# A change to a kernel

A Trainium2 kernel in raw Bass. Each change is traced through the code before it is run; then its result is given, and at the end why.

## The inputs

From the reference program:

~~~python
D_MODEL = 1024
BATCH = 1
SEQ = 256
DEPTH = 2
GRID_W = 64
CTX_LEN = 256
HEAD_DIM = 64
ROPE_THETA = 10000.0
Q_BLOCK = 128
MLA_HEADS = 8
MLA_Q_RANK = 256
MLA_KV_RANK = 128
MLA_NOPE = 64
MLA_ROPE = 32
MLA_V = 64
SWA_HEADS = 8
SWA_KV_HEADS = 2
SWA_GROUP = SWA_HEADS // SWA_KV_HEADS
WINDOW = 128
DIFF_HEADS = D_MODEL // (2 * HEAD_DIM)
D_FF = 2816
ALPHA = (2 * DEPTH) ** 0.25
BETA = (8 * DEPTH) ** -0.25
LN_EPS = 1e-5
RMS_EPS = 1e-6
NEG_INF = -1e30
N_EVEN = (DEPTH + 1) // 2
N_ODD = DEPTH // 2
EVEN_Q_SIZES = (MLA_Q_RANK, SWA_HEADS * HEAD_DIM)
EVEN_KV_SIZES = (MLA_KV_RANK, MLA_ROPE, SWA_KV_HEADS * HEAD_DIM, SWA_KV_HEADS * HEAD_DIM)
EVEN_Q_COLS = sum(EVEN_Q_SIZES)
EVEN_IN = EVEN_Q_COLS + sum(EVEN_KV_SIZES)
EVEN_OUT = MLA_HEADS * MLA_V + SWA_HEADS * HEAD_DIM
DIFF_QK_COLS = DIFF_HEADS * 2 * HEAD_DIM
ODD_IN = 3 * DIFF_QK_COLS
ODD_OUT = DIFF_HEADS * 2 * HEAD_DIM
DEPTH_2 = 1
D_MIX = 2 * D_MODEL
D_SSD = D_MIX // 2
D_SC = D_MIX - D_SSD
CHUNK = 128
def setup_inputs(seed=0):
    out = dict(first_inputs(seed))
    for name, value in second_inputs(seed + 1).items():
        if name != "x":
            out[name + "_2"] = value
    return out
def setup_inputs(seed=0):
    import zlib
    import numpy as np
    out = dict(_drawn_inputs(seed))
    spreads = {}
    factors = {'b_mod': 4.126,
     'ffn_conv_b': 6.977,
     'mla_q_norm': 8.0,
     'mla_w_qb': 3.184,
     'mla_kv_norm': 8.0,
     'swa_sink': 8.0,
     'diff_lam_q1': 3.116,
     'diff_lam_k2': 5.614,
     'diff_subln_g': 35.689,
     'sc_norm_2': 3.288,
     'norm_ffn_2': 2.896,
     'router_group_b_2': 33.216,
     'router_expert_b_2': 3.875,
     'norm_final_2': 22.785}
    for name, (base, spread) in spreads.items():
        noise = np.random.default_rng([zlib.crc32(name.encode()), seed]).standard_normal(out[name].shape)
        drawn = base * np.exp(spread * noise) if base else spread * noise
        out[name] = __import__('jax').numpy.asarray(drawn.astype(out[name].dtype))
    for name, factor in factors.items():
        out[name] = (out[name] * factor).astype(out[name].dtype)
    return out
~~~

## The kernel

This version passes the check below. Parts that the changes do not touch are left out, as marked.

~~~python
import math
from contextlib import ExitStack, nullcontext
import numpy as np
import concourse.bass as bass
from concourse import mybir
F32 = mybir.dt.float32
F32R = mybir.dt.float32r
ALU = mybir.AluOpType
ACT = mybir.ActivationFunctionType
AX = mybir.AxisListType
D = 1024
F = 2816
NF = F // 128
S = 256
NT = 272
TOFF = [0, 16, 144]
# ... lines 17 to 25 left out
NL = 256
NQ = NL // 4
LATENT = slice(NT - NL, NT)
# ... lines 29 to 271 left out
        self.engine, self.count = engine, {}
    def up(self, name, *key):
        signal = name.split(".")[0]
        assert self.home.setdefault(signal, self.engine) == self.engine, name
        n = self.count[signal] = self.count.get(signal, 0) + 1
        assert self.value.setdefault((name,) + key, n) == n, (name, key)
        return (self.final[signal] if self.final else None), 1
# ... lines 279 to 284 left out
        self.of = {}
# ... lines 286 to 289 left out
        self.of[key] = self.order.pop(0)
        return self.of[key], self.freed.get(self.of[key])
    def give(self, bank, *mark):
        self.order.append(bank)
        self.freed[bank] = mark
# ... lines 295 to 304 left out
def build(nc, wts, xin, meta, vecs, conds, csts, gains, out):
# ... lines 306 to 308 left out
    index = {key: n for n, (key, _) in enumerate(plan)}
    with ExitStack() as ctx:
# ... lines 311 to 347 left out
        ps = ctx.enter_context(nc.psum_tensor("ps", [128, 8, 512], F32))
# ... lines 349 to 355 left out
        marks, banks, over_banks, chosen = Marks(), Banks(), Banks(), {}
        up, at = marks.up, marks.at
# ... lines 358 to 361 left out
        def B(*key):
            return ps[:, banks.of[key], :]
        def bank(e, *key):
            b, freed = banks.take(*key)
            if freed:
                e.wait_ge(*at(*freed))
            return b
# ... lines 369 to 410 left out
        def act_high(e, n, ahead=3):
            for i in range(high_at[0], min(n + ahead, len(plan))):
                high_at[0] = i + 1
                if whole[i]:
                    continue
                e.wait_ge(*landed(i))
                if turn[i] >= SPLITS:
                    e.wait_ge(*at("used", chunk_of_turn[turn[i] - SPLITS]))
                e.activation(split_parts(i)[0], raw(i), ACT.Copy).then_inc(*up("high", i))
        def dve_low(e, n, ahead=2):
            short = plan[n][0][0] == "gu" and n + 1 < len(plan) and plan[n + 1][0][0] == "mod"
            for i in range(low_at[0], min(n + (3 if short else ahead), len(plan))):
                low_at[0] = i + 1
                if whole[i]:
                    continue
                hi, lo = split_parts(i)
                e.wait_ge(*at("high", i))
                e.tensor_tensor(lo, raw(i), hi.bitcast(F32), ALU.subtract).then_inc(*up("low", i))
# ... lines 429 to 499 left out
        def act_mod(e, l, c):
# ... lines 501 to 503 left out
            if k == 7:
# ... lines 505 to 507 left out
                e.activation(mrow[:, :], B("mod", l, g), ACT.Copy).then_inc(*up("mrow", l, g))
# ... lines 509 to 539 left out
        def act_block_mod(e, f):
# ... lines 541 to 543 left out
            e.activation(mrow[:, 256 * (f % 2):256 * (f % 2) + 256], B("modc", f)[:, 0:256],
                         ACT.Copy).then_inc(*up("mrow", "block", f))
# ... lines 546 to 604 left out
        def pe_last_moments(e, N):
            tag, b = N.tag, [banks.of["moment", N.tag, i] for i in range(2)]
            e.wait_ge(*at("y", tag, 7))
            pe_sums(e, b[0], "o1024", X[:, 7, 0:N.n], N.q, False, True).then_inc(*up("moments.first", tag, 7))
# ... lines 609 to 628 left out
        def act_shift(e, N):
            e.wait_ge(*at("moments.shift_sums", N.tag))
            e.activation(N.SH, B("shift_sums", N.tag)[:, 0:N.q], ACT.Copy).then_inc(*up("shift_row", N.tag))
# ... lines 632 to 650 left out
        def act_norm(e, N, y, full=True):
            tag, n = N.tag, N.n
            e.wait_ge(*at("variance", tag))
            e.activation(N.VR, N.VR, ACT.Sqrt, bias=EPS5, scale=1.0).then_inc(*up("root.dev", tag))
# ... lines 655 to 658 left out
            for j in range(8):
# ... lines 660 to 663 left out
                for s, a, z in halves(n):
                    t = e.activation(hb[:, a:z], N.T8[:, j, a:z], ACT.Identity, scale=fold[:, s, j:j + 1],
                                     bias=fold[:, 2 + s, j:j + 1])
                t.then_inc(*up("input", tag, j))
                e.wait_ge(*at("input", tag, j))
                e.activation(H[0][:, j, :], hb, ACT.Copy).then_inc(*up("norm_high", tag, j))
        def act_residual(e, N, y, j, nx):
            e.activation(y[:, j, 0:nx], N.T8[:, j, 0:nx], ACT.Identity, scale=lnc[:, 0, j:j + 1],
                         bias=lnc[:, 1, j:j + 1]).then_inc(*up("residual", N.tag, j))
# ... lines 673 to 678 left out
        def dve_norm(e, N, y, full=True):
            tag, n, q = N.tag, N.n, N.q
            e.wait_ge(*at("moments.first", tag, 7))
# ... lines 682 to 834 left out
        def act_ffn(e, F_, put_off):
            l, n = F_.l, F_.n
            H2 = ffn_parts(n)
            for half in range(2):
                for i in range(HALF):
# ... lines 840 to 847 left out
                    e.activation(F_.T[:, z, :], B("gate", l, f)[:, 0:n], ACT.Identity, scale=V(f"cw{l}", 22 + f),
                                 bias=V(f"cb{l}", f)).then_inc(*up("middle", l, f))
# ... lines 850 to 858 left out
                    e.activation(H2[0][:, i, :], F_.SG[:, z, :], ACT.Copy).then_inc(*up("part_high", l, f))
# ... lines 860 to 887 left out
                    e.tensor_tensor(F_.SG[:, z, :], F_.SG[:, z, :], B("up", l, f)[:, 0:n],
                                    ALU.mult).then_inc(*up("gated", l, f))
# ... lines 890 to 1020 left out
        def act_keep(e, dst, m, name, done, n=512):
            e.wait_ge(*done)
            e.activation(dst, B(*name)[0:m, 0:n], ACT.Copy).then_inc(*up(*name))
# ... lines 1024 to 1033 left out
        def act_rms_root(e, name, dst):
            e.wait_ge(*at("sums", name))
            e.activation(dst, B("sums", name), ACT.Sqrt, bias=EPS6, scale=1.0).then_inc(*up("root", name))
# ... lines 1037 to 1043 left out
        def act_first_block(e, j):
# ... lines 1045 to 1048 left out
            e.activation(HT[:, j % 3, 256:512], X[:, j, 256:512], ACT.Identity, scale=modv[0][:, 8 + j, 1:2],
                         bias=modv[0][:, j, 1:2]).then_inc(*up("h_high.ctx", j))
            e.wait_ge(*at("h", j))
            e.wait_ge(*at("h_high.ctx", j))
            e.activation(HP[0][:, j, :], HT[:, j % 3, :], ACT.Copy).then_inc(*up("h_high", j))
        def act_inputs(e):
# ... lines 1055 to 1083 left out
            for j in range(8):
                e.activation(X[:, j, :], X[:, j, :], ACT.Copy, scale=ALPHA).then_inc(*up("residual", "x", j))
            act_keep(e, QS[:, 1, :], 128, ("kept.qs", 1), at("used", c[0]))
            e.wait_ge(*at("turned.vs"))
            e.activation(VS, B("turned.vs").rearrange("p (c m) -> p c m", c=4), ACT.Copy).then_inc(*up("vs_tokens"))
# ... lines 1089 to 1130 left out
        def act_keys(e, h):
            e.wait_ge(*at("key_tile", h))
            e.activation(KM[0:64, h % 4, :], B("keys", h)[0:64, :], ACT.Copy).then_inc(*up("keys", h))
# ... lines 1134 to 1140 left out
        def act_queries(e, h):
            e.wait_ge(*at("query_tile", h))
            e.activation(QM[0:96, h % 4, :], B("queries", h)[0:96, :], ACT.Copy).then_inc(*up("queries", h))
# ... lines 1144 to 1175 left out
        def act_heads(e):
            for k in range(4):
                e.wait_ge(*at("vm_tile", k))
                e.activation(VM[:, k, :], B("vm", k), ACT.Copy).then_inc(*up("vm", k))
# ... lines 1180 to 1290 left out
        def act_scores(e, j):
# ... lines 1292 to 1295 left out
            for s in range(2):
# ... lines 1297 to 1300 left out
                for q in range(query_tiles(j)):
                    t = e.activation(PA3[z][s][:, n * q:n * q + n], B("scores", j, s)[:, n * q:n * q + n], ACT.Exp,
                                     bias=column(nm, j, s, q), scale=sc, accum_out=column(sm, j, s, q))
                t.then_inc(*up("exp", j, s))
            if kind == "swa":
                e.activation(columns(es, j), columns(es, j), ACT.Exp).then_inc(*up("exp", j, 2))
# ... lines 1307 to 1330 left out
        def act_turn(e, j):
# ... lines 1332 to 1334 left out
            e.activation(PTA[:, j % 2, 1, :], B("turned_p", j, 1), ACT.Copy).then_inc(*up("p_act", j))
# ... lines 1336 to 1364 left out
        def act_values(e, j):
            if last_of_tile(j):
# ... lines 1367 to 1370 left out
                e.activation(OT, B("o", *out_key(j))[:, 0:256], ACT.Copy).then_inc(*up("o_copy", j))
# ... lines 1372 to 1375 left out
        def act_values_high(e, j):
            if last_of_tile(j):
                e.wait_ge(*at("o_unit", *out_key(j)))
                e.activation(out_block(0, j), OT, ACT.Copy).then_inc(*up("o_high", j))
# ... lines 1380 to 1420 left out
        def act_diff_inputs(e):
# ... lines 1422 to 1434 left out
            for i in range(4):
                n = index["din", 8 + i]
                act_high(e, n)
                for c in range(0, 4, 2):
                    e.wait_ge(*(at("used", n) if c else at("tile", "vd", i)))
                    e.activation(Vd[:, c:c + 2, 256 * i:256 * i + 256], B("vd", i, c).rearrange("p (c n) -> p c n", c=2),
                                 ACT.Copy).then_inc(*up("vd", i, c))
            for i in range(4):
                c = index["din", i]
                act_high(e, c)
                for m in range(2):
                    h = 2 * i + m
                    act_keep(e, Qd[:, h, :], 128, ("kept.qd", h), at("used", c) if m else at("tile", "kept.qd", h), 256)
                    if i == 0 and m == 0:
                        e.wait_ge(*at("lam.sums"))
                        e.activation(lm[:, 2:4], lm[:, 0:2], ACT.Exp).then_inc(*up("lam_exp"))
# ... lines 1451 to 1493 left out
        HEADS = (range(6), range(6, 8))
# ... lines 1495 to 1512 left out
        def pe_spread_weights(e, part):
            e.wait_ge(*at("diff_weighed.head", part))
# ... lines 1515 to 1521 left out
        def act_diff(e):
# ... lines 1523 to 1541 left out
            for h in range(8):
                e.wait_ge(*at("od_unit", h))
                e.activation(OD[0][:, h, :], Qd[:, h, :], ACT.Copy).then_inc(*up("od_high", h))
        def act_diff_turn(e, j):
            if j >= 2:
                e.wait_ge(*at("diff_values", j - 2))
            for qt in range(2):
                e.wait_ge(*at("diff_turned", j, qt))
                e.activation(*diff_turned(j, qt), ACT.Copy).then_inc(*up("diff_p", j, qt))
# ... lines 1551 to 1554 left out
        def dve_head_limit(e, part):
            w, z = part_of(weight, part), part_of(share[:, 0, :, :], part)
            e.scalar_tensor_tensor(out=w, in0=z, scalar=1e-6, in1=z, op0=ALU.mult,
                                   op1=ALU.mult).then_inc(*up("diff_weighed.limit", part))
            e.wait_ge(*at("head_sum", HEADS[part][-1]))
            e.wait_ge(*at("diff_weighed.limit", part))
            e.tensor_tensor(w, w, head_sums(part), ALU.add).then_inc(*up("diff_weighed.square", part))
        def act_head_root(e, part):
            w = part_of(weight, part)
            e.wait_ge(*at("diff_weighed.square", part))
            e.activation(w, w, ACT.Sqrt).then_inc(*up("root.head", part))
        def dve_head_weight(e, part):
            w = part_of(weight, part)
            e.wait_ge(*at("root.head", part))
            e.reciprocal(w, w).then_inc(*up("diff_weighed.head", part))
        def dve_diff(e):
            e.tensor_scalar(sg, V("subln"), 1.0 - LAM_INIT, None, ALU.mult).then_inc(*up("diff_weighed.gain"))
            for i in range(3, 11):
# ... lines 1573 to 1580 left out
                if i == 9:
                    dve_head_limit(e, 0)
                    dve_head_weight(e, 0)
                    dve_low(e, index["dout", 1], 1)
# ... lines 1585 to 1613 left out
        def act_diff_scores(e, j, qts=(0, 1)):
            c0, z = 4 * (j % 3), j % 3
            e.wait_ge(*at("diff_max.shift", j))
            for qt in qts:
                for a in range(2):
# ... lines 1619 to 1621 left out
                    e.activation(P3[z][:, qt, :] if a else PAD[:, z, qt, :], B("diff_scores", j, i), ACT.Exp,
                                 bias=nm[:, c0 + i:c0 + i + 1], scale=0.125,
# ... lines 1624 to 1655 left out
        def pe_head_sum(e, h):
            part = int(h >= HEADS[1][0])
            b = bank(e, "head_sums", part) if h == HEADS[part][0] else banks.of["head_sums", part]
# ... lines 1659 to 1663 left out
            if h == HEADS[part][-1]:
                banks.give(b, "diff_weighed.square", part)
# ... lines 1666 to 1672 left out
        YSP = tuple(t[:, :, LATENT] for t in YP)
        top[0] = 0
        ZS, XC, YC = area(8, NT), area(16, NT), area(8, NL)
# ... lines 1676 to 1679 left out
        EE = [EE3[:, z, :] for z in range(3)] + [cst[:, late:late + 656]]
# ... lines 1681 to 1683 left out
        CV = spare[:, 0:816].rearrange("p (a b) -> p a b", a=3)
        CG = spare[:, 816:1360].rearrange("p (a b) -> p a b", a=2)
        YS = XC[:, 8:16, LATENT]
# ... lines 1687 to 1690 left out
        def pe_stat(e, tag, j, sq, warm, x):
            e.wait_ge(*at("stat_square_act", tag, j))
            t = pe_sums(e, banks.of["stat", tag], "o1024", sq[:, j, :], NT // 4, j == 0, j == 7)
            if j == 7:
                t.then_inc(*up("stat", tag))
                banks.give(banks.of["stat", tag], "root.stat", tag)
# ... lines 1697 to 1703 left out
        def act_stat_root(e, tag):
            e.wait_ge(*at("stat", tag))
            e.activation(STAT_ROWS[tag], B("stat", tag)[:, 0:NT // 4], ACT.Sqrt, bias=EPS6,
                         scale=1.0).then_inc(*up("root.stat", tag))
# ... lines 1708 to 1728 left out
        def pe_token_turn(e, tag, n, row):
            b = bank(e, "tokens.turned", tag)
            e.wait_ge(*at("token.row", tag))
            for c in range(3):
                o, m = TOFF[c], TLEN[c]
# ... lines 1734 to 1754 left out
        def win_done(f):
            c = index["win", f // 2]
            return at("used", c) if f % 2 else at("tile", "win", f)
        def pe_win(e):
            bank(e, "stat", "mix")
            bs = [[bank(e, "win", 2 * i + m) for m in range(2)] for i in range(2)]
            w = split_parts(index["win", 0])[0]
# ... lines 1762 to 1765 left out
            four_tiles(e, [index["win", i] for i in range(2)], [[ps[:, b, 0:NT] for b in bi] for bi in bs], YP,
                       [("win", 0), ("win", 2)], ("u_low",))
            for i in range(12):
                c = index["win", i]
                if i > 1:
                    weights(e, c)
                for m in range(2):
                    f = 2 * i + m
                    if i > 1:
                        pe_win_tile(e, c, m, ("win", f))
                    banks.give(banks.of["win", f], *(("gate_z", f) if f < 8 else ("conv_x", f - 8, 2)))
# ... lines 1777 to 1780 left out
        def act_joined(e, j):
            e.activation(R[:, j, 16:NT], N11.T8[:, j, :], ACT.Identity, bias=V("ln2b1", j),
                         scale=1.0).then_inc(*up("residual", "n11", j))
        def act_win(e):
            e.wait_ge(*META)
            e.activation(ZS[:, :, 0:16], MT.rearrange("p (a b) -> p a b", a=8), ACT.Square)
            for j in range(8):
                e.wait_ge(*at("scaled", "n11", j))
                e.activation(ZS[:, j, 16:NT], N11.T8[:, j, :], ACT.Square, bias=V("ln2b1", j),
                             scale=1.0).then_inc(*up("stat_square_act", "mix", j))
# ... lines 1791 to 1793 left out
            e.activation(R[:, :, 0:16], MT.rearrange("p (a b) -> p a b", a=8), ACT.Copy).then_inc(*up("joined"))
            for j in range(2, 8):
                act_joined(e, j)
            for j in range(8):
                e.wait_ge(*at("normed", "mix", j))
                e.activation(YP[0][:, j, :], UB[:, j, :], ACT.Copy).then_inc(*up("u_high", j))
            for i in range(12):
                act_high(e, index["win", i])
                for f in (2 * i - 2, 2 * i - 1):
                    if f >= 0:
                        act_win_tile(e, f)
                if i == 2:
                    act_time(e)
        def act_win_tile(e, f):
            if f < 8:
                e.wait_ge(*win_done(f))
                e.activation(ZS[:, f, LATENT], B("win", f)[:, LATENT], ACT.Silu).then_inc(*up("gate_z", f))
                return
            x = f - 8
            z = x % 3
            e.wait_ge(*win_done(f))
            if x >= 3:
                e.wait_ge(*at("xc", x - 3))
            a = first_token(f)
            e.activation(CV[:, z, a:NT], B("win", f)[:, a:NT], ACT.Identity, scale=V("scw", 48 + x),
                         bias=V("scb", x)).then_inc(*up("conv_tap", x))
            e.wait_ge(*at("conv_x", x, 2))
            e.activation(XC[:, x, a:NT], CV[:, z, a:NT], ACT.Silu).then_inc(*up("xc", x))
        def dve_win_tile(e, f):
            if f < 8:
                return
            x = f - 8
            z = x % 3
            e.wait_ge(*at("conv_tap", x))
            o = first_token(f)
            for i, a in enumerate((2, 1, 0)):
                sft = 3 - a
                if i:
                    e.wait_ge(*at("conv_x", x, i - 1))
                e.scalar_tensor_tensor(out=CV[:, z, o + sft:NT], in0=B("win", f)[:, o:NT - sft],
                                       scalar=V("scw", 16 * a + x), in1=CV[:, z, o + sft:NT], op0=ALU.mult,
                                       op1=ALU.add).then_inc(*up("conv_x", x, i))
        def dve_win(e):
# ... lines 1837 to 1841 left out
            for i in range(12):
                dve_low(e, index["win", i])
                for f in (2 * i - 2, 2 * i - 1):
                    if f >= 0:
                        dve_win_tile(e, f)
# ... lines 1847 to 1850 left out
        def act_time(e):
# ... lines 1852 to 1854 left out
            e.activation(dab, dab, ACT.Exp, scale=-1.0).then_inc(*up("time", 1))
            e.activation(aex[:, 0:16], V("alog", 0, 16), ACT.Exp)
            e.wait_ge(*at("time", 1))
            e.activation(dtl, dab, ACT.Ln, bias=1.0, scale=1.0).then_inc(*up("time", 2))
        def dve_time(e):
            e.memset(dtr, 0.0).then_inc(*up("token.zero"))
            e.wait_ge(*at("tokens.turned", "dt"))
            e.wait_ge(*at("token.zero"))
            for c in range(3):
                n = TLEN[c]
                t = e.tensor_tensor(dtr[0:n, 16 * c:16 * c + 16], B("tokens.turned", "dt")[0:n, 16 * c:16 * c + 16],
                                    V("dtb", 0, 16)[0:n, :], ALU.add)
            t.then_inc(*up("token.sum", "dt"))
            e.wait_ge(*at("time", 2))
            e.scalar_tensor_tensor(out=dtt, in0=dtr, scalar=0.0, in1=dtl, op0=ALU.max, op1=ALU.add).then_inc(*up("token.step"))
            aeb = aex[:, 0:16].unsqueeze(1).to_broadcast([128, 3, 16])
            e.wait_ge(*at("token.step"))
            e.scalar_tensor_tensor(out=dA.rearrange("p (c h) -> p c h", c=3), in0=dtt.rearrange("p (c h) -> p c h", c=3),
                                   scalar=-1.0, in1=aeb, op0=ALU.mult, op1=ALU.mult).then_inc(*up("token.decay"))
        def act_sc_tile(e, f):
            x, part = divmod(f, 3)
            if part == 1:
                e.wait_ge(*win_done(24 + f))
                if x >= 2:
                    e.wait_ge(*at("sc_sum", x - 2))
                e.activation(CG[:, x % 2, 14:NT], B("win", 24 + f)[:, 14:NT], ACT.Copy).then_inc(*up("sc_gate", x))
            elif part == 2:
                e.wait_ge(*at("sc_out", x, 4))
                e.activation(CG[:, x % 2, LATENT], YC[:, x, :], ACT.Square).then_inc(*up("sc_square", x))
        def dve_sc_tile(e, f):
            x, part = divmod(f, 3)
            if part != 2:
                return
            z, zz = x % 3, x % 2
            wv = lambda a: V("shw", 8 * a + x)
            e.wait_ge(*at("sc_gate", x))
            e.wait_ge(*win_done(24 + f))
            e.tensor_tensor(CG[:, zz, 14:NT], CG[:, zz, 14:NT], B("win", 24 + f)[:, 14:NT],
                            ALU.mult).then_inc(*up("sc_out", x, 0))
            e.wait_ge(*at("sc_out", x, 0))
            if x == 0:
                e.wait_ge(*at("xc", 15))
            e.tensor_scalar(CV[:, z, LATENT], CG[:, zz, LATENT], wv(2), None, ALU.mult).then_inc(*up("sc_out", x, 1))
            e.wait_ge(*at("sc_out", x, 1))
            e.scalar_tensor_tensor(out=CV[:, z, LATENT], in0=CG[:, zz, 15:NT - 1], scalar=wv(1), in1=CV[:, z, LATENT],
                                   op0=ALU.mult, op1=ALU.add).then_inc(*up("sc_out", x, 2))
            e.wait_ge(*at("sc_out", x, 2))
            e.scalar_tensor_tensor(out=CV[:, z, LATENT], in0=CG[:, zz, 14:NT - 2], scalar=wv(0), in1=CV[:, z, LATENT],
                                   op0=ALU.mult, op1=ALU.add).then_inc(*up("sc_out", x, 3))
            e.wait_ge(*at("sc_out", x, 3))
            e.tensor_tensor(YC[:, x, :], CV[:, z, LATENT], B("win", 24 + f - 2)[:, LATENT],
                            ALU.mult).then_inc(*up("sc_out", x, 4))
        def pe_sc_sum(e, x, first, last):
            b = bank(e, "sc_sum", first) if x == first else banks.of["sc_sum", first]
            r = 2 * (x - first)
            e.wait_ge(*at("sc_square", x))
            t = pe_quarters(e, b, C("strip")[:, 14 - r:46 - r], CG[:, x % 2, LATENT], x == first, x == last)
            t.then_inc(*up("sc_sum", x))
            if x == last:
                banks.give(b, "root.sc", first)
        def pe_quarters(e, b, strip, x, start, stop):
            q = NQ
            for g in range(4):
                t = e.matmul(ps[32 * g:32 * g + 32, b, 0:q], strip, x[:, q * g:q * g + q], start=start, stop=stop)
            return t
        def act_sc_root(e, first, last):
            e.wait_ge(*at("sc_sum", last))
            if first:
                e.wait_ge(*at("spread.sc", 5))
            e.activation(sc_quarter, B("sc_sum", first)[:, 0:NQ], ACT.Sqrt, bias=EPS6,
                         scale=1.0).then_inc(*up("root.sc", first))
        def dve_sc_inverse(e, first):
            e.wait_ge(*at("root.sc", first))
            e.reciprocal(sc_quarter, sc_quarter).then_inc(*up("inverse.sc", first))
        def pe_sc_norm(e, first, last, of):
            e.wait_ge(*at("inverse.sc", of))
            q = NQ
            for x in range(first, last + 1):
                b = bank(e, "spread.sc", x)
                for g in range(4):
                    for h in range(2):
                        c = 32 * g + 2 * (x - of) + h
# ... lines 1937 to 1940 left out
        def act_sc_norm(e, first, last):
            for x in range(first, last + 1):
                e.wait_ge(*at("sc_unit", x))
                e.activation(YCP[0][:, x, :], YC[:, x, :], ACT.Copy).then_inc(*up("yc_high", x))
        def dve_sc_norm(e, first, last):
            def low(x):
                e.wait_ge(*at("yc_high", x))
                e.tensor_tensor(YCP[1][:, x, :], YC[:, x, :], YCP[0][:, x, :].bitcast(F32),
                                ALU.subtract).then_inc(*up("yc_low", x))
            for x in range(first, last + 1):
                e.wait_ge(*at("spread.sc", x))
                e.scalar_tensor_tensor(out=YC[:, x, :], in0=YC[:, x, :], scalar=V("shn", x), in1=B("spread.sc", x)[:, 0:NL],
                                       op0=ALU.mult, op1=ALU.mult).then_inc(*up("sc_unit", x))
                if x > first:
# ... lines 1955 to 1991 left out
        def pe_token_x(e, c):
            o, n = TOFF[c], TLEN[c]
            for a in range(2):
                b = bank(e, "cb.token_x", c, a)
                e.wait_ge(*at("xc", 4 * a + 3))
                for m in range(4):
                    t = e.transpose(ps[0:n, b, 128 * m:128 * m + 128], XC[:, 4 * a + m, o:o + n], ident)
                t.then_inc(*up("cb.token_x", c, a))
                banks.give(b, "xd", c, a)
        def dve_token_x(e, c):
            n = TLEN[c]
            for a in range(2):
                db = dtt[0:n, 16 * c + 8 * a:16 * c + 8 * a + 8].unsqueeze(2).to_broadcast([n, 8, 64])
                e.wait_ge(*at("cb.token_x", c, a))
                e.tensor_tensor(XD[0:n, c, 512 * a:512 * a + 512].rearrange("p (h q) -> p h q", h=8),
# ... lines 2007 to 2043 stand in the diff
            e.tensor_tensor(EZ[:, 272:656], EZ[:, 272:656], CBm[:, h // 4, 272:656],
                            ALU.mult).then_inc(*up("head_mixed", h))
        def pe_head_out(e, h):
            if h % 2 == 0:
                return
            x = h // 2
            b = bank(e, "y", x)
            pair = (h - 1, h)
            for i in pair:
                e.wait_ge(*at("head_mixed", i))
            if h == 1:
                e.wait_ge(*at("xd", 2, 1))
            for c, o, a, n in ((0, 16, 16, 256), (1, 16, 272, 256), (2, 144, 528, 128)):
                for i in pair:
                    r = 64 * (i % 2)
                    t = e.matmul(ps[r:r + 64, b, o:o + n], XD[0:TLEN[c], c, 64 * i:64 * i + 64],
                                 EE[i % 4][0:TLEN[c], a:a + n], start=c == 0, stop=c == 2)
# ... lines 2061 to 2067 left out
        def dve_head_out(e, h):
            if h % 2:
                x = h // 2
                e.wait_ge(*at("head_out", h))
                e.scalar_tensor_tensor(out=YS[:, x, :], in0=XC[:, x, LATENT], scalar=V("dskip", x),
                                       in1=B("y", x)[:, LATENT], op0=ALU.mult,
                                       op1=ALU.add).then_inc(*up("y_gated.skip", x))
                e.wait_ge(*at("y_gated.skip", x))
                e.tensor_tensor(YS[:, x, :], YS[:, x, :], ZS[:, x, LATENT], ALU.mult).then_inc(*up("y_gated", x))
        def act_head_out(e, h):
            if h % 2:
                x = h // 2
                e.wait_ge(*at("y_gated", x))
                e.activation(XC[:, x, LATENT], YS[:, x, :], ACT.Square).then_inc(*up("y_square", x))
        def pe_group_sum(e, x):
            g = x // 2
            e.wait_ge(*at("y_square", x))
            t = pe_quarters(e, banks.of["group_sums",], C("strip4")[:, 3 - g:35 - g], XC[:, x, LATENT], x == 0, x == 7)
            if x == 7:
                t.then_inc(*up("group_sums"))
                banks.give(banks.of["group_sums",], "root.group")
        def step_heads(i, decay, output):
            if i < 16:
                decay(i)
            if 0 <= i - 2 < 16:
                output(i - 2)
        def pe_scan(e, f):
# ... lines 2095 to 2098 left out
            elif f < 5:
# ... lines 2100 to 2102 left out
            else:
                step_heads(f - 5, lambda h: pe_head_decay(e, h), lambda h: pe_head_out(e, h))
# ... lines 2105 to 2107 left out
        def act_scan(e, f):
            if f == 20:
                act_sc_root(e, 0, 5)
            act_sc_tile(e, f)
            if f in (21, 22):
                act_sc_norm(e, 3 * f - 63, 3 * f - 61)
            if f >= 5:
                step_heads(f - 5, lambda h: act_head_decay(e, h), lambda h: act_head_out(e, h))
        def dve_scan(e, f):
            if f == 20:
                dve_sc_inverse(e, 0)
            dve_sc_tile(e, f)
            if f in (21, 22):
                dve_sc_norm(e, 3 * f - 63, 3 * f - 61)
            if f == 0:
                dve_decay_sums(e)
            elif f < 5:
                dve_group_cb(e, f - 1)
# ... lines 2126 to 2132 stand in the diff
                weights(e, c)
                for m in range(2):
                    f = 2 * i + m
                    x, part = divmod(f, 3)
                    pe_win_tile(e, c, m, ("win", 24 + f))
                    if f:
                        pe_scan(e, f - 1)
                    if part == 1:
                        banks.give(banks.of["win", 24 + f], "sc_gate", x)
                    elif part == 2:
                        banks.give(banks.of["win", 24 + f], "sc_out", x, 0)
# ... lines 2144 to 2167 stand in the diff
            e.activation(sd_root, B("group_sums")[:, 0:NQ], ACT.Sqrt, bias=EPS6, scale=1.0).then_inc(*up("root.group"))
            act_sc_root(e, 6, 7)
            act_sc_norm(e, 6, 7)
        def dve_last_tiles(e):
            e.wait_ge(*at("root.group"))
            e.reciprocal(sd_root, sd_root).then_inc(*up("inverse.group"))
            dve_sc_inverse(e, 6)
            dve_low(e, index["wout", 1, 1])
            dve_sc_norm(e, 6, 7)
        def pe_wout_tiles(e, half, i, order):
            c = index["wout", half, i]
            w = split_parts(c)
            for m, k in order:
                if i == 0 and m == 0:
                    e.wait_ge(*at("yc_low" if half else "ys_low", k))
                t = mm3(e, ps[:, banks.of["wout", half, 2 * i + m], 0:NL], w,
# ... lines 2184 to 2186 left out
        def pe_wout(e):
            early = [(m, k) for k in range(6) for m in range(2)]
            late = [(m, k) for m in range(2) for k in (6, 7)]
            for i in range(4):
# ... lines 2191 to 2204 left out
                for n in range(2) if i == 1 else (i,):
                    for m in range(2):
                        banks.give(banks.of["wout", 1, 2 * n + m], "mixed", 1, 2 * n + m)
# ... lines 2208 to 2210 left out
            for i in range(4):
                weights(e, index["wout", 0, i])
                for m in range(2):
# ... lines 2214 to 2216 left out
                    banks.give(banks.of["wout", 0, j], "mixed", 0, j)
# ... lines 2218 to 2220 left out
            for c in range(2):
                banks.give(banks.of["logits", c], "route.logits")
        GROUPS = (range(4), range(4, 6), range(6, 8))
        GROUP_OF = (0, 0, 0, 0, 1, 1, 2, 2)
        def pe_tokens(e, j):
# ... lines 2226 to 2231 left out
            for c in range(2):
                t = e.transpose(ps[:, banks.of["turned_r", c, g], o:o + 128], R[:, j, 16 + 128 * c:144 + 128 * c], ident)
                if j == GROUPS[g][-1]:
                    t.then_inc(*up("gather.turned_r", c, g))
                    banks.give(banks.of["turned_r", c, g], "gathered_dve.low", c, g)
            if j == 0:
                e.wait_ge(*at("mixed.router"))
            for c in range(2):
                t = e.matmul(ps[:, banks.of["logits", c], 0:20], R[:, j, 16 + 128 * c:144 + 128 * c], V("rw", 20 * j, 20),
# ... lines 2241 to 2247 left out
        def act_turned(e, g):
# ... lines 2249 to 2254 left out
            for c in range(2):
                e.activation(UT[0][:, c, group_columns(c, g)], turned(c, g), ACT.Copy).then_inc(*up("gathered_act.high", c, g))
            for c in range(2):
                e.activation(RT[:, c, group_columns(c, g)], turned(c, g), ACT.Copy).then_inc(*up("gathered_act.kept", c, g))
        def act_spread_root(e):
            e.wait_ge(*at("route.square"))
            e.activation(rstd, mean_square, ACT.Sqrt, bias=EPS6, scale=1.0 / D).then_inc(*up("root.tokens"))
# ... lines 2262 to 2276 left out
        def act_wout(e):
            for half in (1, 0):
                for i in range(4):
                    act_high(e, index["wout", half, i])
                    if half:
                        if i == 0:
                            act_last_tiles(e)
                        for x in (2 * i, 2 * i + 1):
                            e.wait_ge(*at("ys_unit", x))
                            e.activation(YSP[0][:, x, :], YS[:, x, :], ACT.Copy).then_inc(*up("ys_high", x))
                    elif i > 1:
                        act_turned(e, i - 2)
            act_turned(e, 2)
        def dve_wout(e):
# ... lines 2291 to 2293 left out
            for half in (1, 0):
                for i in range(4):
                    c = index["wout", half, i]
                    dve_low(e, c)
                    if half and i == 0:
                        dve_last_tiles(e)
                    for m in range(2):
                        j = 2 * i + m
                        e.wait_ge(*(at("used", c) if m else at("tile", "wout", half, i)))
                        e.tensor_tensor(R[:, j, LATENT], R[:, j, LATENT], B("wout", half, j)[:, 0:NL],
# ... lines 2304 to 2313 left out
                    elif i > 1:
# ... lines 2315 to 2425 left out
        def dve_weights(e):
            gl = lg[:, :, 0:4]
            e.tensor_reduce(gm, gl, AX.X, ALU.max).then_inc(*up("route", "group_most"))
            e.scalar_tensor_tensor(out=by_group(h1), in0=beaten[:, :, 1:5, :], scalar=0.5, in1=chosen_group(), op0=ALU.is_lt,
                                   op1=ALU.mult).then_inc(*up("route", "first"))
            e.wait_ge(*at("route", "group_most"))
            e.tensor_tensor(ew, gl, over(gm), ALU.subtract).then_inc(*up("route", "group_gap"))
            e.wait_ge(*at("route", "first"))
            e.tensor_tensor(h2, mask, h1, ALU.subtract).then_inc(*up("route", "second"))
            e.wait_ge(*at("route", "second"))
# ... lines 2436 to 2458 left out
        def act_route(e, name, wait, x):
            e.wait_ge(*at("route", wait))
            e.activation(x, x, ACT.Exp).then_inc(*up("route_exp." + name))
# ... lines 2462 to 2500 left out
        def act_xg(e, q):
            for j in (0, 2):
                e.wait_ge(*at("gather", q, j))
                for i in range(2):
                    t = e.activation(XG[:, 1 - q % 2, 2 * j + i, :], B("gather", q, j)[:, 256 * i:256 * i + 256], ACT.Copy,
                                     scale=V("nffn", 2 * j + i))
# ... lines 2507 to 2536 left out
        def act_pt(e, p):
# ... lines 2538 to 2540 left out
            e.activation(PT[:, p % 4, :], B("gather.turn", p)[:, 0:NL], ACT.Copy).then_inc(*up("gathered_act.pt", p))
# ... lines 2542 to 2568 left out
        def act_other(e, kind, p, i):
# ... lines 2570 to 2576 left out
            if (kind, p, i) == LAST:
                e.wait_ge(*at("used.pair", q - 2))
                for n in range(2):
                    e.wait_ge(s_last[n], 32)
                    e.activation(OTHER[q % 2][:, 1024 * n:1024 * n + 1024], m[:, bass.ds(v + a + 1024 * n, 1024)],
                                 ACT.Copy).then_inc(*up("other", q, n))
# ... lines 2583 to 2586 left out
            e.activation(OTHER[q % 2], m[:, bass.ds(v + a, SLOT)], ACT.Copy).then_inc(*up("other", q))
# ... lines 2588 to 2687 left out
        def act_silu(e, p):
# ... lines 2689 to 2693 left out
            e.activation(SGE, B("eg", p), ACT.Silu, scale=CW[:, p, 1:2]).then_inc(*up("expert_silu", p))
        def act_y(e, p):
            if p:
                e.wait_ge(*at("scatter", p - 1, 3))
            for n in range(2):
                e.wait_ge(*(at("tile", "ey") if p == NP - 1 and n == 0 else at("used.pair", chunk_step("ed", p, 1))))
                e.activation(Y[0][:, 512 * n:512 * n + 512], B("ey", p, n), ACT.Copy).then_inc(*up("y_high", p, n))
# ... lines 2701 to 2892 left out
        def act_last_norm(e):
# ... lines 2894 to 2898 left out
            for c in range(2):
                e.wait_ge(*at("gathered_dve.last_sum", c))
                e.activation(last_rstd[:, c:c + 1], last_rstd[:, c:c + 1], ACT.Sqrt, bias=EPS6,
                             scale=1.0 / D).then_inc(*up("root.last", c))
# ... lines 2903 to 3066 left out
        for engine, program in (("PE", tensor_program), ("ACT", scalar_program), ("DVE", vector_program),
                                ("SP", sync_program), ("POOL", pool_program)):
# ... lines 3069 to 3085 left out
            run("PE", tensor_program, e)
# ... lines 3087 to 3111 left out
~~~

## The check

Each version is built for the chip and then run in the instruction-level simulator with its race detector on. The run must end, and the outputs must be finite and agree with the reference within bounds. A version can fail by a data race, a semaphore race, a deadlock, NaN or inf, wrong values, a read of memory that it has not written, or a refusal by the build. The simulator fills memory that was never written with NaN and refuses most reads of bytes that still belong to an earlier tile.

## Change 1, to the kernel above

~~~diff
--- before.py
+++ after.py
@@ -2007,37 +2007,42 @@
                                 B("cb.token_x", c, a)[0:n, :].rearrange("p (h q) -> p h q", h=8), db,
                                 ALU.mult).then_inc(*up("xd", c, a))
         def pe_head_decay(e, h):
-            b = bank(e, "head", h)
+            b = banks.of["head", h - 1] if h % 2 else bank(e, "head", h)
+            banks.of["head", h] = b
             for c in (1, 2):
-                o = TOFF[c]
+                o = 256 * (h % 2) + 128 * (c - 1)
                 d = dA[:, 16 * c + h:16 * c + h + 1].to_broadcast([128, 128])
                 t = e.matmul(ps[:, b, o:o + 128], d, C("tri"), start=True, stop=True)
             t.then_inc(*up("head", h))
-            banks.give(b, "head_exp.far", h)
+            if h % 2:
+                banks.give(b, "head_exp.far", h)
         def head_bias(h):
             return lambda i, n: bias6[0:n, 16 * i + h:16 * i + h + 1]
+        def head_decays(h):
+            o = 256 * (h % 2)
+            return B("head", h)[:, o:o + 128], B("head", h)[:, o + 128:o + 256]
         def act_head_decay(e, h):
             EZ = EE[h % 4]
-            b, bc = B("head", h), head_bias(h)
+            (first, second), bc = head_decays(h), head_bias(h)
             e.wait_ge(*at("head_mixed.near", h))
             if h >= 4:
                 e.wait_ge(*at("head_out", h - 4))
-            e.activation(EZ[0:16, 16:144], b[0:16, 16:144], ACT.Exp, bias=bc(3, 16), scale=1.0)
-            e.activation(EZ[0:16, 144:272], b[0:16, 144:272], ACT.Exp, bias=bc(4, 16), scale=1.0)
-            e.activation(EZ[:, 400:528], b[:, 144:272], ACT.Exp, bias=bc(5, 128),
-                         scale=1.0).then_inc(*up("head_exp.far", h))
+            e.activation(EZ[0:16, 16:144], first[0:16, :], ACT.Exp, bias=bc(3, 16), scale=1.0)
+            e.activation(EZ[0:16, 144:272], second[0:16, :], ACT.Exp, bias=bc(4, 16), scale=1.0)
+            e.activation(EZ[:, 400:528], second, ACT.Exp, bias=bc(5, 128), scale=1.0).then_inc(*up("head_exp.far", h))
             e.activation(EZ[:, 272:400], EZ[:, 272:400], ACT.Exp)
             e.activation(EZ[:, 528:656], EZ[:, 528:656], ACT.Exp).then_inc(*up("head_exp", h))
-        def dve_head_decay(e, h):
+        def dve_head_near(e, h):
             EZ = EE[h % 4]
-            b, bc = B("head", h), head_bias(h)
+            (first, second), bc = head_decays(h), head_bias(h)
             e.wait_ge(*at("decay_bias"))
             e.wait_ge(*at("head", h))
             if h >= 4:
                 e.wait_ge(*at("head_out", h - 4))
-            e.tensor_scalar(EZ[:, 272:400], b[:, 16:144], bc(1, 128), 0.0, ALU.add, ALU.min)
-            e.tensor_scalar(EZ[:, 528:656], b[:, 144:272], bc(2, 128), 0.0, ALU.add,
-                            ALU.min).then_inc(*up("head_mixed.near", h))
+            e.tensor_scalar(EZ[:, 272:400], first, bc(1, 128), 0.0, ALU.add, ALU.min)
+            e.tensor_scalar(EZ[:, 528:656], second, bc(2, 128), 0.0, ALU.add, ALU.min).then_inc(*up("head_mixed.near", h))
+        def dve_head_mix(e, h):
+            EZ = EE[h % 4]
             e.wait_ge(*at("head_exp", h))
             e.wait_ge(*at("cb_masked", h // 4, 1))
             e.tensor_tensor(EZ[0:16, 16:272], EZ[0:16, 16:272], CBm[0:16, h // 4, 16:272], ALU.mult)
@@ -2126,7 +2131,13 @@
                 if f < 4:
                     dve_token_x(e, f - 1)
             else:
-                step_heads(f - 5, lambda h: dve_head_decay(e, h), lambda h: dve_head_out(e, h))
+                i = f - 5
+                if i < 16:
+                    dve_head_near(e, i)
+                if 0 <= i - 1 < 16:
+                    dve_head_mix(e, i - 1)
+                if 0 <= i - 2 < 16:
+                    dve_head_out(e, i - 2)
         def pe_second_half(e):
             for i in range(12):
                 c = index["win", 12 + i]
@@ -2144,24 +2155,26 @@
                         banks.give(banks.of["win", 24 + f - 2], "sc_out", x, 4)
             pe_scan(e, 23)
         def act_second_half(e):
+            act_high(e, index["win", 12])
+            act_win_tile(e, 22)
+            act_win_tile(e, 23)
             for i in range(12):
-                act_high(e, index["win", 12 + i])
-                if i == 0:
-                    act_win_tile(e, 22)
-                    act_win_tile(e, 23)
-                for f in (2 * i - 1, 2 * i):
-                    if f >= 0:
-                        act_scan(e, f)
+                if i:
+                    act_scan(e, 2 * i - 1)
+                if i < 11:
+                    act_high(e, index["win", 13 + i])
+                act_scan(e, 2 * i)
             act_scan(e, 23)
         def dve_second_half(e):
+            dve_low(e, index["win", 12])
+            dve_win_tile(e, 22)
+            dve_win_tile(e, 23)
             for i in range(12):
-                dve_low(e, index["win", 12 + i])
-                if i == 0:
-                    dve_win_tile(e, 22)
-                    dve_win_tile(e, 23)
-                for f in (2 * i - 1, 2 * i):
-                    if f >= 0:
-                        dve_scan(e, f)
+                if i:
+                    dve_scan(e, 2 * i - 1)
+                if i < 11:
+                    dve_low(e, index["win", 13 + i])
+                dve_scan(e, 2 * i)
             dve_scan(e, 23)
         def act_last_tiles(e):
             e.wait_ge(*at("group_sums"))
~~~

### Trace

1. The diff, in order.
 - `pe_head_decay`: an odd head reuses the bank of head h-1. Columns become 0:256 for even h and 256:512 for odd h. The bank is given back only after the odd head, marked `head_exp.far`, h.
 - `head_decays`: new helper giving two 128-column views.
 - `act_head_decay`: same three PSUM reads through the new views.
 - `dve_head_decay` is split into `dve_head_near` and `dve_head_mix`.
 - `dve_scan`: order is near(i), mix(i-1), out(i-2).
 - `act_second_half` and `dve_second_half`: `act_high` and `dve_low` for chunk 13+i move between scans 2i-1 and 2i.

2. Indices of the views. Head 0 uses `o = 256*0 + 128*(c-1)`, so c=1 writes 0:128 and c=2 writes 128:256. Head 1 writes 256:384 and 384:512. Head 15 does the same as head 1, ending at column 512, the 2 KiB edge. The readers take `o:o+128` and `o+128:o+256` with the same o. Old columns 16:144 correspond to `first` and 144:272 to `second`; destinations in EZ are unchanged. Shapes are [16,128] and [128,128] on both sides. The arithmetic is right.

3. Written bits. Each matmul has `start=True, stop=True`. Head 1's first matmul clears the bits of the bank, head 0's columns included. Does that lose head 0? The PSUM page of the Trainium skill says that such a matmul clears bits and not data, and no later matmul accumulates onto head 0's columns. Its values survive.

4. Split DVE order. At i=0 only near(0) runs. At i=1: near(1), mix(0). At i=2: near(2), mix(1), out(0), which does nothing for an even head. At i=3: near(3), mix(2), out(1). At i=16, which is f=21: mix(15), out(14). At i=17: out(15). The last call is f=23, i=18, so no head is missed.
 The signal `head_mixed` now counts near0=1, near1=2, mixed0=3, near2=4, mixed1=5. One engine makes all these increments in program order, and `up` records the values, so a wait for near(2) asks for 4. No two engines share the signal.

5. Can the split hang? PE step 3 does decay(3), then output(1), waiting for mixed(0) and mixed(1). DVE gives mixed(1) at its step 2, after near(2), which needs `head`, 2 from PE step 2. That is already issued. Mix(1) also needs `head_exp`, 1, from ACT step 1, which needs near(1). Step 10 is alike: output(8) is skipped, and step 11's output(9) needs mixed(9), made at DVE step 10. `head_out` for h-4 is needed by near(h): for h=4 the pair (0,1) is sent at PE step 3. Every edge points to an earlier step, so no cycle appears here.

6. EZ hazards. EE has four slots. Near(i) writes slot i%4 while mix(i-1) works on another slot. ACT waits for `head_mixed.near`, and mix waits for `head_exp`, so near → exp → mix remains ordered by semaphores. Near(i) is still behind `head_out`, h-4, covering PE reads of that slot. The lines producing `head_out` are left out, but neither its name nor its place in the order changes.

7. Moved split work. For i=3, ACT does scan(5), `act_high` of win 16 (through win 18), then scan(6). It may wait for `used` of an older chunk; SPLITS is not printed. If that is win 15, PE must finish tile 24+7, which follows `pe_scan(5)`; ACT has then done scan(5). That tile's bank comes from a FIFO list. 54 text `dve_low` of win 16 reaches win 17, whose `high` ACT issued in an earlier trip. With the printed lines no cycle shows, though SPLITS stays unseen.

8. Bank supply. An even head's bank now stays live until the next odd head. With two win tiles, sc_sum, group_sums and one head or y bank, the peak is about five of eight. `take` should not run dry. Head 2's `bank(e, "head", 2)` takes a bank whose mark, if it was a head's, is `head_exp.far` of the odd head; that is ACT's last PSUM read of the pair. Near(odd) precedes it by semaphore and near(even) precedes near(odd) on DVE's in-order queue. Reuse of a whole bank is guarded.

9. Inside the pair: what orders head 1's write against head 0's reads? PE step 0 issues head 0 and increments `head`. DVE then waits `at("head", 0)` and reads columns 0:256 of bank b on all 128 partitions. ACT, after near(0), reads the same columns. At PE step 1 the line is `b = banks.of["head", h - 1]`: no `bank()` call, hence no wait on any freed mark. The matmuls write columns 256:512 of b, again on 128 partitions. The old line took a bank through `bank(e, "head", h)`, which waited for its former readers; that wait has gone for odd heads.

10. Does another PE wait supply the order? Between `pe_scan(5)` and `pe_scan(6)` PE runs tile 24+7.
 - Its bank wait is on an older mark. `sc_out` marks of scan 5 or before come from `dve_sc_tile(5)`, ahead of near(0) in `dve_scan(5)`.
 - `weights` for this trip was called before `pe_scan(5)`.
 - `sc_square`, 1 is sent by `act_sc_tile` in `act_scan(5)`, before `act_head_decay(0)` there.
 - `head_mixed` is waited for by PE only in `pe_head_out(1)`, at step 3.
 Lines 2105 to 2107 are left out, but none of the printed waits up to head 1 requires `head_mixed.near`, 0 or `head_exp.far`, 0. In step 3, `decay(3)` also precedes `output(1)`, so that output's waits come after head 3's write.

11. Does disjointness of columns save it? The PSUM page says that TensorE writing and VectorE or ScalarE reading one bank in one 32-partition quadrant together is a collision whichever columns are touched, and that guarding must be by bank and quadrant. All four quadrants overlap here. So head 1's write and head 0's reads are an unordered conflict in one bank, repeated for up to eight pairs.

12. Weighing. Indices, semaphore counts and bank reuse all hold. A hang through the unseen SPLITS is a weak possibility. The fault found is on the first pair: odd `pe_head_decay` writes a bank still being read, with its wait removed. The forecast is a PSUM bank conflict reported as a race; the doubt is whether the check judges by bank or only by bytes, since the bytes are disjoint and the values would be right.

Verdict before the run: it fails with a data race (chance of passing: 32 in 100).

### Result

The version failed with a data race.

~~~text
PsumBankConflict: PSUM bank conflict (core 0): PE WRITE(ps) and the earlier DVE READ(ps) both use PSUM bank 3, partitions 0-31, and nothing orders them: the earlier instruction is DVE instruction #1150 and engine PE is only synchronized with DVE instructions through #1138.
Prior Instruction I-5893 : DVE TensorScalarPtr out=[dt.float32@arena_set+14928:[[16800, 128], [1, 128]]] in=[dt.float32@ps_set+1664:[[4096, 128], [1, 128]], dt.float32@arena_set+16688:[[16800, 128], [1, 1]], 0] op0=AluOpType.add reverse0=False op1=AluOpType.min reverse1=False apply_transpose=False is_tensor_scalar_addr=False is_scalar_tensor_tensor=False is_tensor_tensor_scan=False negate_second_output=False  update:S[head_mixed]++1
Current Instruction I-14745 :  PE Matmult out=[dt.float32@ps_set+1792:[[4096, 128], [1, 128]]] in=[dt.float32@cst_set+2176:[[2675, 128], [1, 128]], dt.float32@arena_set+16577:[[16800, 128], [0, 128]]] start_tensor_calc=True stop_tensor_calc=True tile_size=(128, 128) tile_position=(0, 0) 
~~~

## Trying a fix

Step 9 found this fault: in bank 3, from `ps_set+1536`, head 1's write starts at +1792 while DVE #1150 reads head 0's second half at +1664, and PE knows DVE only through #1138. The odd write must wait for both readers; `head_exp.far`, h - 1 covers them.

~~~diff
--- before.py
+++ after.py
@@ -2008,4 +2008,6 @@
                                 ALU.mult).then_inc(*up("xd", c, a))
         def pe_head_decay(e, h):
+            if h % 2:
+                e.wait_ge(*at("head_exp.far", h - 1))
             b = banks.of["head", h - 1] if h % 2 else bank(e, "head", h)
             banks.of["head", h] = b
~~~

ACT reaches `head_exp.far` of the even head after `head_mixed.near`, so the wait covers DVE's and ACT's reads. It also keeps near(odd) on DVE off ACT's even reads. The risk is a hang: PE at scan 2i now needs ACT's scan 2i-1, which precedes `act_high` of win 13+i and needs only PE's earlier scans. Left-out SPLITS, bank marks and a later fault in the moved split work keep some doubt, but the edges found all point backwards. Chance of passing: 83 in 100.

The patched version passed the check.

The pass confirms that the added wait removes the reported conflict and that no hang or second fault follows; the patched version was not run on a chip. It cures the fault and keeps the shared bank and the moved split work. It gives up overlap inside a pair: PE cannot write the odd head until ACT's `head_exp.far`. The forecast's "needs only PE's earlier scans" is false: `act_scan(e, 7)` also needs tile 24+7 and DVE's near(2).

## Why change 1 failed

The deciding rule, in the PSUM page of the Trainium skill, is conflict by bank and quadrant, not by bytes. Before the change each head took its bank through `bank(e, "head", h)`, which waited for the mark of that bank's former readers, and no other head shared it. By that page a chip is harmed too if the accesses overlap in time: `PSUM_COLLISION`, status 1004, wrong data read (not run).

The trace in hindsight. The forecast was right. Step 9 decided it; step 10 searched the other PE waits and step 11 supplied the bank and quadrant rule. The result settles step 12's doubt: the checker judges by bank, although the columns are disjoint. Step 5's "Every edge points to an earlier step" is false as written: near(i) needs `head` from PE's step i, and ACT's step i needs near(i). These edges stay within one step and run from PE to DVE to ACT, so they close no cycle. Steps 7 and 8 rested on left-out lines: SPLITS, the bank order and the FIFO estimate of free banks. Step 10 rested partly on unseen lines of `pe_scan`, and the message confirms it for the reported pair. The first run stopped at the race and left the weak suspicion of a hang open. The patched version keeps the moved `act_high` and `dve_low` and ran to the end, so neither move hangs there.

To carry over. When two PSUM tiles are packed into one bank and share a quadrant, check that accesses to them by different engines are ordered, a write against the other tile's readers and reads by two engines alike, because disjoint columns do not separate engines in one bank and quadrant; look especially where a bank-taking call that carried the wait is skipped.
